# A change to a kernel

A Trainium2 kernel in raw Bass. Each change is traced through the code before it is run; then its result is given, and at the end why.

## The inputs

From the reference program:

~~~python
D_MODEL = 2048
BATCH = 1
SEQ = 256
DEPTH = 2
CHUNK = 64
Q_BLOCK = 128
N_MIXERS = 2
MLA_HEADS = 16
Q_LORA = 512
KV_LORA = 512
NOPE_DIM = 128
ROPE_DIM = 64
V_DIM = 128
ROPE_THETA = 10000.0
SB_HEADS = 16
SB_HEAD_DIM = D_MODEL // SB_HEADS
N_MEM = 256
MEM_HEADS = 4
MEM_HEAD_DIM = 128
D_FF = 5632
CONV_W = 3
EPS = 1e-6
N_A = (DEPTH + 1) // 2
N_B = DEPTH // 2
kernel_name = "hybrid_mla_stickbreaking_convffn_trunk"
_drawn_inputs = setup_inputs
def setup_inputs(seed: int = 0) -> dict:
    key = jax.random.key(seed)
    ks = jax.random.split(key, 24)
    f32 = jnp.float32
    def w(k, shape, fan_in):
        return jax.random.normal(k, shape, f32) * (fan_in ** -0.5)
    def gain(k, shape):
        return 1.0 + 0.01 * jax.random.normal(k, shape, f32)
    D = D_MODEL
    return {
        "x": jax.random.normal(ks[0], (BATCH, SEQ, D), f32),
        "mem": jax.random.normal(ks[1], (BATCH, N_MEM, D), f32),
        "positions": jnp.broadcast_to(jnp.arange(SEQ, dtype=jnp.int32), (BATCH, SEQ)),
        "norm_mix": gain(ks[2], (DEPTH, D)),
        "norm_mem_q": gain(ks[3], (DEPTH, D)),
        "norm_mem_kv": gain(ks[4], (DEPTH, D)),
        "norm_ffn": gain(ks[5], (DEPTH, D)),
        "norm_final": gain(ks[6], (D,)),
        "mla_w_down": w(ks[7], (N_A, D, Q_LORA + KV_LORA + ROPE_DIM), D),
        "mla_q_norm": gain(ks[8], (N_A, Q_LORA)),
        "mla_w_uq": w(ks[9], (N_A, Q_LORA, MLA_HEADS * (NOPE_DIM + ROPE_DIM)), Q_LORA),
        "mla_kv_norm": gain(ks[10], (N_A, KV_LORA)),
        "mla_w_ukv": w(ks[11], (N_A, KV_LORA, MLA_HEADS * (NOPE_DIM + V_DIM)), KV_LORA),
        "mla_w_o": w(ks[12], (N_A, MLA_HEADS * V_DIM, D), MLA_HEADS * V_DIM),
        "sb_w_qkv": w(ks[13], (N_B, D, 3 * SB_HEADS * SB_HEAD_DIM), D),
        "sb_w_o": w(ks[14], (N_B, SB_HEADS * SB_HEAD_DIM, D), SB_HEADS * SB_HEAD_DIM),
        "mem_w_q": w(ks[15], (DEPTH, D, MEM_HEADS * MEM_HEAD_DIM), D),
        "mem_w_kv": w(ks[16], (DEPTH, D, 2 * MEM_HEADS * MEM_HEAD_DIM), D),
        "mem_w_o": w(ks[17], (DEPTH, MEM_HEADS * MEM_HEAD_DIM, D), MEM_HEADS * MEM_HEAD_DIM),
        "ffn_w_in": w(ks[18], (DEPTH, D, 2 * D_FF), D),
        "ffn_conv_w": w(ks[19], (DEPTH, CONV_W, 2 * D_FF), CONV_W),
        "ffn_conv_b": 0.02 * jax.random.normal(ks[20], (DEPTH, 2 * D_FF), f32),
        "ffn_w_out": w(ks[21], (DEPTH, D_FF, D), D_FF),
    }
def setup_inputs(seed=0):
    import zlib
    import numpy as np
    out = dict(_drawn_inputs(seed))
    spreads = {}
    factors = {'norm_mix': 8.0,
     'norm_mem_q': 8.0,
     'norm_mem_kv': 8.0,
     'norm_ffn': 5.396,
     'norm_final': 5.573,
     'mla_q_norm': 8.0,
     'mla_kv_norm': 8.0,
     'ffn_conv_b': 2.817}
    for name, (base, spread) in spreads.items():
        noise = np.random.default_rng([zlib.crc32(name.encode()), seed]).standard_normal(out[name].shape)
        drawn = base * np.exp(spread * noise) if base else spread * noise
        out[name] = __import__('jax').numpy.asarray(drawn.astype(out[name].dtype))
    for name, factor in factors.items():
        out[name] = (out[name] * factor).astype(out[name].dtype)
    return out
~~~

## The kernel

This version passes the check below. Parts that the changes do not touch are left out, as marked.

~~~python
import math
from contextlib import ExitStack
import numpy as np
import concourse.bass as bass
from concourse import mybir
D_MODEL, TOK, DEPTH = 2048, 256, 2
HEADS, HEAD_DIM, ROPE = 16, 128, 64
LORA = 512
MEM_HEADS = 4
D_FF = 5632
EPS = 1e-6
THETA = 10000.0
CHUNK = 64
P = 128
KT = D_MODEL // P
LT = LORA // P
FT = D_FF // P
GROUPS = FT // 4
TWO = 2
UNIT = 1024
RING = 4
AHEAD = RING - 1
PAIRS = HEADS // 2
BIG = -1.0e30
NORMS = ["mix0", "memq0", "memkv0", "ffn0", "mix1", "memq1", "memkv1", "ffn1", "final"]
GAIN = {n: i * KT for i, n in enumerate(NORMS)}
GAIN["cq"] = len(NORMS) * KT
GAIN["ckv"] = GAIN["cq"] + LT
CONV = GAIN["ckv"] + LT
INV_FREQ = CONV + DEPTH * 4 * 2 * FT
# ... lines 31 to 37 stand in the diff
        plan[name] = tuple(at)
        length[name] = units
        for _ in range(units):
            at[1] += chunks
            chunk_end.append(at[1])
        at[0] += units
        at[2] += 0 if in_one_part(name) else tiles
    for layer in range(DEPTH):
# ... lines 46 to 54 left out
        else:
            for p in range(PAIRS):
                phase(f"sq{p}", 4, 2, 2)
                phase(f"sk{p}", 4, 2, 2)
                phase(f"sv{p}", 4, 2, 0)
        phase(f"memk{layer}", 8, 4, 4)
        for g in range(4):
            phase(f"wo{layer}_{g}", 8, 4, 4)
# ... lines 63 to 66 left out
        for g in range(GROUPS):
            phase(f"gate{layer}_{g}", 8, 4, 4)
            phase(f"up{layer}_{g}", 8, 4, 4)
        for g in range(4):
            phase(f"out{layer}_{g}", FT // 2, 4, 4)
    plan["end"] = tuple(at)
    return plan, length, chunk_end
PLAN, PLAN_UNITS, CHUNK_END = stream_plan()
# ... lines 75 to 77 left out
    return next(c for c, (lo, hi) in enumerate(X_LOTS) if lo <= n < hi)
EARLY = {0: [("A", 0), ("A", 1)], 1: [("B", 0), ("A", 2)], 2: [("B", 1), ("A", 3)], 3: [("B", 2), ("B", 3)]}
EARLIER = {0: [("A", 0), ("A", 1), ("B", 0)], 1: [("A", 2), ("A", 3), ("B", 1)], 2: [("B", 2), ("B", 3)]}
SHORT = {0: [("A", 0), ("A", 1), ("B", 0), ("B", 1)], 1: [("A", 2), ("A", 3), ("B", 2), ("B", 3)]}
# ... lines 82 to 87 stand in the diff
        self.it, self.units, self.chunks, self.tiles, self.heads, self.products = it, units, chunks, tiles, heads, products
    def _add(self, base, step):
        return base if self.it is None or step == 0 else self.it * step + base
    def unit(self, n): return self._add(n, self.units)
# ... lines 92 to 98 left out
HERE = At()
def build(nc, stream, x_in, mem_in, pos_in, cols_in, mats_in, masks_in, out):
# ... lines 101 to 103 left out
    with ctx:
        def sb(name, shape, dt=f32):
            return ctx.enter_context(nc.sbuf_tensor(name, shape, dt))
        def sem(name):
            return ctx.enter_context(nc.semaphore(name))
# ... lines 109 to 111 left out
        x = sb("x", [P, KT, TOK])
        h = sb("h", [P, KT, 2 * TOK], f32r)
        act_at = nc.sbuf_base
        act = sb("act", [P, FT, 2 * TOK], f32r)
        HEAD_END = HEADS + 2 * LT
        attn = nc.alloc_sbuf_tensor_at("attn", [P, (FT - HEAD_END) * 2 * TOK], f32, offset=act_at + HEAD_END * 2 * TOK * 4)
        used = [0]
        def part(n):
            used[0] += n
            assert used[0] <= (FT - HEAD_END) * 2 * TOK
# ... lines 122 to 146 left out
        low = sb("low", [P, 2, TOK])
# ... lines 148 to 156 left out
        rstd_x = sb("rstd_x", [P, TOK + 2])
        rstd_m = sb("rstd_m", [P, TOK + 2])
        acc = sb("acc", [P, TOK])
        sq = sb("sq", [P, TOK])
# ... lines 161 to 169 left out
        chunks_done = sem("chunks_done")
        low_copied = sem("low_copied")
        tile_summed = sem("tile_summed")
# ... lines 173 to 208 left out
        conv_ready = sem("conv_ready")
        conv_step = sem("conv_step")
        conv_done = sem("conv_done")
        gate_ready = sem("gate_ready")
# ... lines 213 to 218 stand in the diff
        y_stored, y_pool_stored = sem("y_stored"), sem("y_pool_stored")
        block = ctx.enter_context(nc.Block())
        NORM = {n: i for i, n in enumerate(
            ["mix0", "cq", "ckv", "memkv0", "memq0", "ffn0", "mix1", "memkv1", "memq1", "ffn1", "final"])}
        OP0, n_op = {}, 0
        for name in ("mix0", "cq", "ckv", "memkv0", "memq0", "memv0", "ffn0", "mix1", "memkv1", "memq1", "memv1", "ffn1"):
            OP0[name] = n_op
            n_op += LT if name in ("cq", "ckv") else KT // 2 if name.startswith("memv") else KT
        X0 = {"memq0": 0, "ffn0": KT, "mix1": 2 * KT, "memq1": 3 * KT, "ffn1": 4 * KT, "final": 5 * KT}
# ... lines 228 to 232 left out
        FFN_TILES = 2 * FT
        def norm_width(norm):
            return TOK + 2 if norm in COLUMN_NORMS else TOK
        def half(g):
            return 0 if g % 2 else 4
        EARLY_MEMORY = {(0, 2): (0,), (0, 3): (1, 2), (1, 0): (3,), (1, 1): (4,), (1, 2): (5,), (1, 3): (6, 7)}
        def kept_memory(layer, k):
            first = k < KT // 2
# ... lines 241 to 245 left out
        def chunk_of(phase, unit, j):
            v = PLAN[phase][0] + unit
            before = CHUNK_END[v - 1] if v else 0
            return before + j + 1
        def last_squares(n):
            return (low, tot)[(n - KT + 4) // 2][:, n % 2, :]
# ... lines 252 to 258 left out
        def _(sp):
# ... lines 260 to 271 left out
            for n in range(POOL_TILES, KT, 2):
                sp.wait_ge(y_ready, n - POOL_TILES + 2)
                sp.dma_start(out[n:n + 2, :, :].rearrange("t p n -> p t n"), y_tiles(n)).then_inc(y_stored, 16)
            sp.wait_ge(y_stored, 16 * (KT - POOL_TILES) // 2)
            sp.wait_ge(y_pool_stored, 16 * POOL_TILES // 2)
        @block.gpsimd
        def _(pool):
# ... lines 279 to 283 left out
            def sum_squares(norm, n, count, tile):
# ... lines 285 to 289 left out
                step(nc.gpsimd.tensor_tensor(sq[:, :], tile, tile, ALU.mult))
                if n < count - 1:
                    step(nc.gpsimd.tensor_tensor(acc[:, :], acc[:, :], sq[:, :], ALU.add))
                else:
                    nc.gpsimd.tensor_tensor(acc[:, :], acc[:, :], sq[:, :], ALU.add).then_inc(squares_summed, 1)
            def load_mem(c):
                pool.dma_start(mem_ring[:, c % 2, :, :], mem_in[4 * c:4 * c + 4, :, :].rearrange("t p n -> p t n")).then_inc(mem_landed[c % 2], 16)
            def x_norm(norm, count=KT):
# ... lines 298 to 300 left out
            def mem_norm(layer):
                norm = f"memkv{layer}"
                for c in range(4):
                    pool.wait_ge(mem_landed[c % 2], 16 * mem_loads(layer, 4 * c, False))
                    for t in range(4):
                        sum_squares(norm, 4 * c + t, KT, mem_ring[:, c % 2, t, :])
# ... lines 307 to 309 left out
            for n in range(KT):
                pool.wait_ge(x_landed[x_lot(n)], 16)
                sum_squares("mix0", n, KT, x[:, n, :])
# ... lines 313 to 324 left out
            pool.wait_ge(prod_lo, FT)
# ... lines 326 to 331 left out
            x_norm("final", KT - 4)
            pool.wait_ge(rstd_ready, NORM["final"] + 1)
            for n in range(POOL_TILES):
                pool.wait_ge(final_gained, n + 1)
                nc.gpsimd.tensor_tensor(y_tile(n), tmp[:, n * TOK:(n + 1) * TOK], rstd_x[:, 0:TOK], ALU.mult).then_inc(y_pool, 1)
        @block.scalar
        def _(a):
            def split(v, at=HERE):
                if v >= N_UNITS:
                    return
                s = v % RING
                a.wait_ge(w_in[s], at.ring(16 * (v // RING + 1)))
                if v >= RING:
                    a.wait_ge(chunks_done, at.chunk(CHUNK_END[v - RING]))
                nc.scalar.activation(w_hi[:, s, :], w_raw[:, s, :], ACT.Copy).then_inc(hi_split, 1)
            def take_low(t, bank, chunk, at=HERE):
                a.wait_ge(chunks_done, at.chunk(chunk))
                if t >= 2:
                    a.wait_ge(tile_summed, at.tile(t - 1))
                nc.scalar.activation(low[:, t % 2, :], banks[bank][:, TOK:2 * TOK], ACT.Copy).then_inc(low_copied, 1)
# ... lines 352 to 359 left out
            def x_hi(norm, n):
                a.wait_ge(x_ready, X0[norm] + n + 1)
                if norm != "final":
                    operand_hi(h[:, n, 0:TOK], x[:, n, :], GAIN[norm] + n)
                elif n < POOL_TILES:
                    nc.scalar.activation(tmp[:, n * TOK:(n + 1) * TOK], x[:, n, :], ACT.Identity,
                                         scale=cols[:, GAIN[norm] + n:GAIN[norm] + n + 1], bias=0.0).then_inc(final_gained, 1)
                elif n >= KT - 4:
                    nc.scalar.activation(last_squares(n), x[:, n, :], ACT.Square).then_inc(last_squared, 1)
            def residual_side(phase, norm, g, bank0, places):
                _, _, t0 = PLAN[phase]
# ... lines 371 to 377 stand in the diff
                        else:
                            x_hi(norm, 4 * g + j)
                return side
            def exps(s, segs, scale, bank, at=HERE, to=probs, behind=0):
# ... lines 382 to 398 left out
            a.dma_start(cols[:, 0:KT], cols_in[:, 0:KT]).then_inc(gain_landed, 16)
            a.preload_act_table_set("natural_log_exp_and_others")
            a.wait_ge(gain_landed, 16)
            for v in range(AHEAD):
# ... lines 403 to 405 left out
                split(v)
            v0 = PLAN["cq"][0]
            for l in range(8):
                split(v0 + l + AHEAD)
                if l == 2:
                    a.dma_start(rope_a.bitcast(i32), pos_in).then_inc(pos_landed, 16)
                    a.dma_start(mats[:, :, :], mats_in).then_inc(consts_landed, 16)
                    a.dma_start(cols[:, KT:N_COLS], cols_in[:, KT:N_COLS]).then_inc(consts_landed, 16)
                    a.dma_start(masks[:, :], masks_in).then_inc(consts_landed, 16)
                for n in (2 * l + 6, 2 * l + 7):
                    if n < KT:
# ... lines 417 to 419 left out
            v0, _, t0 = PLAN["ckv"]
            for l in range(8):
                split(v0 + l + AHEAD)
                if l == 0:
                    root("mix0", rstd_x[:, :])
# ... lines 425 to 434 left out
            for l in range(2):
                split(v0 + l + AHEAD)
# ... lines 437 to 442 left out
            def mla_stage(p, at, attend):
# ... lines 444 to 447 left out
                def early_memory(i):
                    if at is HERE:
                        for k in EARLY_MEMORY.get((p, i), ()):
                            mem_hi(0, k)
                split(v0 + AHEAD, at)
                early_memory(0)
                split(v0 + 1 + AHEAD, at)
# ... lines 455 to 459 left out
                split(v0 + 2 + AHEAD, at)
# ... lines 461 to 464 left out
                split(v0 + 3 + AHEAD, at)
# ... lines 466 to 535 left out
            def projections(layer):
                norm = f"memq{layer}"
                for g in range(4):
                    phase = f"wo{layer}_{g}"
                    v0 = PLAN[phase][0]
                    side = residual_side(f"wo{layer}_{g - 1}", norm, g - 1, half(g - 1), EARLY) if g else None
                    for l in range(8):
                        split(v0 + l + AHEAD)
                        if g == 0 and l == 0:
                            root(f"memkv{layer}", rstd_m[:, :])
                        if g == 0 and l < 4:
                            take_low(PLAN[f"memk{layer}"][2] + l, l, chunk_of(f"memk{layer}", 7, l))
                        if side:
                            side(l)
                v0 = PLAN[f"memq{layer}"][0]
                again = [k for k in range(KT) if kept_memory(layer, k)[2]]
                side = residual_side(f"wo{layer}_3", norm, 3, half(3), EARLY)
                for l in range(8):
                    split(v0 + l + AHEAD)
                    side(l)
# ... lines 556 to 559 left out
                for l in range(8):
                    split(PLAN[f"memv{layer}"][0] + l + AHEAD)
                    if l == 0:
                        root(norm, rstd_x[:, :])
# ... lines 564 to 569 left out
                split(PLAN[f"memo{layer}_0"][0] + AHEAD)
                for i in range(MEM_HEADS):
                    head_hi(o0 + i, act[:, i, 0:TOK], half(4) + 3 - i % 2)
                split(PLAN[f"memo{layer}_0"][0] + 1 + AHEAD)
                for g in range(1, 4):
                    side = residual_side(f"memo{layer}_{g - 1}", f"ffn{layer}", g - 1, half(g), SHORT)
                    for l in range(2):
                        split(PLAN[f"memo{layer}_{g}"][0] + l + AHEAD)
                        side(l)
            def ffn(layer):
                last_norm = "mix1" if layer == 0 else "final"
                c0 = CONV + layer * 4 * FFN_TILES
                n0 = layer * FFN_TILES
                p0 = layer * FT
# ... lines 584 to 588 left out
                def tile_side(is_up, g, at, it):
                    phase = f"{'up' if is_up else 'gate'}{layer}_{g}"
                    t0 = PLAN[phase][2]
                    first = n0 + 8 * g + 4 * is_up
                    def linear(j):
                        n = first + j
                        a.wait_ge(u_ready, at.tile(n + 1))
                        nc.scalar.activation(conv[:, j % 2, :], u_ext[:, j % 2, 2:TOK + 2], ACT.Identity,
                                             scale=conv_col(2, 4 * g + j + is_up * FT, it),
                                             bias=conv_col(3, 4 * g + j + is_up * FT, it)).then_inc(conv_ready, 1)
# ... lines 599 to 608 left out
                    def take(j):
                        take_low(t0 + j, half(1 + is_up) + j, chunk_of(phase, 7, j), at)
                    steps = {"take": take, "taps": linear, "finish": finish}
                    def side(l):
                        for kind, j in FFN_STEPS.get(l, ()):
                            steps[kind](j)
                    return side
                def stage(phase, n_units, side, at=HERE):
                    for l in range(n_units):
                        split(PLAN[phase][0] + l + AHEAD, at)
                        side(l)
                stage(f"gate{layer}_0", 8, residual_side(f"memo{layer}_3", f"ffn{layer}", 3, half(4), EARLY))
                root(f"ffn{layer}", rstd_x[:, :])
                a.preload_act_table_set("silu_and_others")
                with a.Fori(0, (GROUPS - 1) // TWO) as it:
                    at = At(it, units=TWO * 16, chunks=TWO * 64, tiles=TWO * 8, products=TWO * 4)
                    for g in range(TWO):
                        stage(f"up{layer}_{g}", 8, tile_side(0, g, at, it), at)
                        stage(f"gate{layer}_{g + 1}", 8, tile_side(1, g, at, it), at)
                stage(f"up{layer}_{GROUPS - 1}", 8, tile_side(0, GROUPS - 1, HERE, None))
# ... lines 629 to 635 stand in the diff
            mla_stage(1, HERE, True)
            with a.Fori(0, PAIRS // 2 - 1) as it:
                at = At(it, units=8, chunks=14, tiles=10, heads=4)
                mla_stage(2, at, True)
# ... lines 640 to 643 left out
            stick_stage(0, HERE, residual_side("out0_3", "mix1", 3, half(4), EARLIER), False)
# ... lines 645 to 652 left out
            side = residual_side("out1_3", "final", 3, half(4), EARLY)
            for l in range(4):
                side(l)
            root("final", rstd_x[:, :])
# ... lines 657 to 660 left out
        def _(dve):
            def split(v, at=HERE):
                if v >= N_UNITS:
                    return
                s = v % RING
                dve.wait_ge(hi_split, at.unit(v + 1))
                nc.vector.tensor_tensor(w_lo[:, s, :], w_raw[:, s, :], w_hi[:, s, :], ALU.subtract).then_inc(lo_split, 1)
            def take_sum(t, bank, at=HERE):
                dve.wait_ge(low_copied, at.tile(t + 1))
                nc.vector.tensor_tensor(tot[:, t % 2, :], low[:, t % 2, :], banks[bank][:, 0:TOK], ALU.add).then_inc(tile_summed, 1)
                dve.wait_ge(tile_summed, at.tile(t + 1))
                return tot[:, t % 2, :]
            def whole(phase, unit, j, bank, at=HERE):
                dve.wait_ge(chunks_done, at.chunk(chunk_of(phase, unit, j)))
                return banks[bank][:, 0:TOK]
            def times_rstd(dst, src, rstd, scale=None):
                if scale is None:
                    return nc.vector.tensor_tensor(dst, src, rstd[:, 0:TOK], ALU.mult)
                return nc.vector.scalar_tensor_tensor(dst, src, scale, rstd[:, 0:TOK], ALU.mult, ALU.mult)
# ... lines 680 to 682 left out
            def x_lo(norm, n):
                if norm != "final":
                    operand_lo(h[:, n, TOK:2 * TOK], x[:, n, :], GAIN[norm] + n, h[:, n, 0:TOK], OP0[norm] + n)
            def find_rstd(norm, dst, bank, ratio=1.0):
                i, w = NORM[norm], norm_width(norm)
                v, t, dst = norm_v[:, 0:w], norm_t[:, 0:w], dst[:, 0:w]
                dve.wait_ge(stat_done, i + 1)
                nc.vector.tensor_scalar(v, banks[bank][:, 0:w], ratio, EPS, ALU.mult, ALU.add).then_inc(mean_ready, 1)
                dve.wait_ge(root_ready, i + 1)
                nc.vector.scalar_tensor_tensor(t, dst, -0.5, dst, ALU.mult, ALU.mult).then_inc(newton, 1)
                dve.wait_ge(newton, 2 * i + 1)
                nc.vector.tensor_tensor(t, t, v, ALU.mult).then_inc(newton, 1)
                dve.wait_ge(newton, 2 * i + 2)
                nc.vector.scalar_tensor_tensor(dst, t, 1.5, dst, ALU.add, ALU.mult).then_inc(rstd_ready, 1)
                dve.wait_ge(rstd_ready, i + 1)
            def residual_side(phase, norm, g, bank0, places):
                t0 = PLAN[phase][2]
                def side(l, kinds="AB"):
                    for kind, j in places.get(l, ()):
                        n = 4 * g + j
                        if kind not in kinds:
                            continue
# ... lines 705 to 710 stand in the diff
                        elif norm != "final":
                            x_lo(norm, 4 * g + j)
                return side
            def store_v(dst, bank0, width, rstd, phase, unit, at=HERE, col=0):
                dve.wait_ge(chunks_done, at.chunk(chunk_of(phase, unit, 1)))
                for t in range(2):
                    ins = nc.vector.tensor_scalar(dst(t), banks[bank0 + t][:, col:col + width], rstd[:, TOK + t:TOK + t + 1], None, ALU.mult)
# ... lines 718 to 745 left out
            def rope_angle():
# ... lines 747 to 754 left out
                link(nc.vector.tensor_scalar(rope_a, rope_b, 1.0 / turn, shift, ALU.mult, ALU.add))
                link(nc.vector.tensor_scalar(rope_a, rope_a, shift, None, ALU.subtract))
                link(nc.vector.scalar_tensor_tensor(rope_b, rope_a, -part1, rope_b, ALU.mult, ALU.add))
                link(nc.vector.scalar_tensor_tensor(rope_b, rope_a, -part2, rope_b, ALU.mult, ALU.add))
                link(nc.vector.scalar_tensor_tensor(rope_b, rope_a, -part3, rope_b, ALU.mult, ALU.add))
                nc.vector.tensor_scalar(rope_a, rope_b, math.pi * (1 - 1e-7), -math.pi * (1 - 1e-7), ALU.min, ALU.max).then_inc(angle_ready, 1)
            def rope_cos():
                dve.wait_ge(trig_ready, 1)
                link(nc.vector.tensor_tensor(cos, cos, cos, ALU.mult))
                link(nc.vector.tensor_scalar(cos, cos, -2.0, 1.0, ALU.mult, ALU.add))
            def rotate(n, dsts, bank, at=HERE):
# ... lines 766 to 769 left out
                for rows, dst in dsts:
                    ins = nc.vector.tensor_tensor(dst, rope_b[rows, :], q_rot[rows, :], ALU.add)
# ... lines 772 to 776 left out
            for v in range(AHEAD):
                for n in (2 * v, 2 * v + 1):
                    first_lo(n)
                split(v)
            for l in range(8):
                split(PLAN["cq"][0] + l + AHEAD)
                for n in (2 * l + 6, 2 * l + 7):
                    if n < KT:
                        first_lo(n)
            dve.wait_ge(consts_landed, 48)
            for l in range(8):
                split(PLAN["ckv"][0] + l + AHEAD)
                if l == 0:
                    find_rstd("mix0", rstd_x[:, :], 7)
                if l < 4:
                    times_rstd(latent[:, l, :], whole("cq", 7, l, l), rstd_x).then_inc(latent_ready, 1)
# ... lines 793 to 799 left out
            for l in range(2):
                split(PLAN["krope"][0] + l + AHEAD)
                for n in (2 * l, 2 * l + 1):
                    times_rstd(latent[:, LT + n, :], whole("ckv", 7, n, 4 + n), rstd_x).then_inc(latent_ready, 1)
# ... lines 804 to 810 left out
            def mla_stage(p, at, attend):
# ... lines 812 to 819 left out
                if p == 0:
                    times_rstd(rope_a, whole("krope", 1, 0, 2), rstd_x).then_inc(rope_in, 1)
                split(v0 + AHEAD, at)
                early_memory(0)
                if attend:
                    row_tops(s, SEGS, SOFT, 4, at)
                    times_rstd(rope_a, whole(f"r{p}", 0, 0, 7, at), rstd_q).then_inc(rope_in, 1)
                split(v0 + 1 + AHEAD, at)
                early_memory(1)
                if p == 0:
# ... lines 830 to 832 left out
                    times_rstd(rope_a, whole("r0", 0, 0, 4), rstd_q).then_inc(rope_in, 1)
# ... lines 834 to 837 left out
                times_rstd(q_sb[:, e, 0, :], whole(f"q{p}", 0, 0, qb, at), rstd_q).then_inc(scaled, 1)
                if attend:
                    row_tops(s + 1, SEGS, SOFT, 4, at)
                times_rstd(q_sb[:, e, 1, :], whole(f"q{p}", 0, 1, qb + 1, at), rstd_q).then_inc(scaled, 1)
# ... lines 842 to 849 left out
                for j in range(2):
                    times_rstd(k_sb[:, e, j, :], whole(f"k{p}", 0, j, kb + j, at), rstd_kv).then_inc(scaled, 1)
# ... lines 852 to 861 left out
            def stick_softplus(b, at):
                dve.wait_ge(stick_act, at.product(4 * b + 3))
                nc.vector.scalar_tensor_tensor(sb_sp, banks[STICK_Z][:, 0:384], 0.0, sb_w, ALU.max, ALU.add).then_inc(stick_sp, 1)
                dve.wait_ge(sp_hi_ready, at.head(b + 1))
                nc.vector.tensor_tensor(sp_lo, sb_sp, sp_hi, ALU.subtract).then_inc(sp_split, 1)
            def stick_stage(p, at, side, attend):
# ... lines 868 to 871 left out
                for l in range(12):
# ... lines 873 to 876 left out
                    if l in (4, 5):
                        j = l - 4
                        times_rstd(q_sb[:, e, j, :], take_sum(PLAN[f"sq{p}"][2] + j, qb + j, at), rstd_x, 1.0 / math.sqrt(HEAD_DIM)).then_inc(scaled, 1)
                    if l in (8, 9):
                        j = l - 8
                        times_rstd(k_sb[:, e, j, :], take_sum(PLAN[f"sk{p}"][2] + j, kb + j, at), rstd_x).then_inc(scaled, 1)
# ... lines 883 to 913 left out
            def projections(layer):
                norm = f"memq{layer}"
                for g in range(4):
                    side = residual_side(f"wo{layer}_{g - 1}", norm, g - 1, half(g - 1), EARLY) if g else None
                    for l in range(8):
# ... lines 919 to 921 left out
                        if g == 0 and l < 4:
                            times_rstd(mem_k[:, l, :], take_sum(PLAN[f"memk{layer}"][2] + l, l), rstd_m).then_inc(scaled, 1)
                        if side:
                            side(l)
                side = residual_side(f"wo{layer}_3", norm, 3, half(3), EARLY)
                again = [k for k in range(KT) if kept_memory(layer, k)[2]]
                for l in range(8):
                    split(PLAN[f"memq{layer}"][0] + l + AHEAD)
                    side(l)
# ... lines 931 to 934 left out
                for l in range(8):
# ... lines 936 to 938 left out
                    split(PLAN[f"memv{layer}"][0] + l + AHEAD)
                    if l == 0:
                        find_rstd(norm, rstd_x[:, :], half(3) + 3)
                    if l < 2:
                        for j in (2 * l, 2 * l + 1):
                            times_rstd(q_sb[:, j // 2, j % 2, :], whole(f"memq{layer}", 7, j, half(4) + j), rstd_x).then_inc(scaled, 1)
# ... lines 945 to 949 left out
                for i in range(MEM_HEADS):
                    head_lo(o0 + i, act[:, i, TOK:2 * TOK], act[:, i, 0:TOK], half(4) + 3 - i % 2)
                    if i == 1:
                        split(PLAN[f"memo{layer}_0"][0] + AHEAD)
                split(PLAN[f"memo{layer}_0"][0] + 1 + AHEAD)
                for g in range(1, 4):
                    side = residual_side(f"memo{layer}_{g - 1}", f"ffn{layer}", g - 1, half(g), SHORT)
                    for l in range(2):
                        side(l, "A")
                        split(PLAN[f"memo{layer}_{g}"][0] + l + AHEAD)
                        side(l, "B")
            def ffn(layer):
                last_norm = "mix1" if layer == 0 else "final"
                c0 = CONV + layer * 4 * FFN_TILES
                n0, p0 = layer * FFN_TILES, layer * FT
# ... lines 965 to 969 left out
                def tile_side(is_up, g, at, it):
                    t0 = PLAN[f"{'up' if is_up else 'gate'}{layer}_{g}"][2]
                    first = n0 + 8 * g + 4 * is_up
                    def taps(j):
                        n, c = first + j, 4 * g + j + is_up * FT
                        dve.wait_ge(conv_ready, at.tile(n + 1))
                        nc.vector.scalar_tensor_tensor(conv[:, j % 2, :], u_ext[:, j % 2, 1:TOK + 1], conv_col(1, c, it),
                                                       conv[:, j % 2, :], ALU.mult, ALU.add).then_inc(conv_step, 1)
                        dve.wait_ge(conv_step, at.tile(n + 1))
                        nc.vector.scalar_tensor_tensor(conv[:, j % 2, :], u_ext[:, j % 2, 0:TOK], conv_col(0, c, it),
                                                       conv[:, j % 2, :], ALU.mult, ALU.add).then_inc(conv_done, 1)
# ... lines 981 to 993 left out
                    def take(j):
                        times_rstd(u_ext[:, j % 2, 2:TOK + 2], take_sum(t0 + j, half(1 + is_up) + j, at), rstd_x).then_inc(u_ready, 1)
                    steps = {"take": take, "taps": taps, "finish": finish}
                    def side(l):
                        for kind, j in FFN_STEPS.get(l, ()):
                            steps[kind](j)
                    return side
                def stage(phase, n_units, side, at=HERE):
                    for l in range(n_units):
                        split(PLAN[phase][0] + l + AHEAD, at)
                        side(l)
                stage(f"gate{layer}_0", 8, residual_side(f"memo{layer}_3", f"ffn{layer}", 3, half(4), EARLY))
                find_rstd(f"ffn{layer}", rstd_x[:, :], half(4) + 3)
                nc.vector.memset(u_ext[:, :, 0:2], 0.0).then_inc(pads_zero, 1)
                dve.wait_ge(pads_zero, layer + 1)
                with dve.Fori(0, (GROUPS - 1) // TWO) as it:
                    at = At(it, units=TWO * 16, chunks=TWO * 64, tiles=TWO * 8, products=TWO * 4)
                    for g in range(TWO):
                        stage(f"up{layer}_{g}", 8, tile_side(0, g, at, it), at)
                        stage(f"gate{layer}_{g + 1}", 8, tile_side(1, g, at, it), at)
# ... lines 1014 to 1020 stand in the diff
            mla_stage(1, HERE, True)
            with dve.Fori(0, PAIRS // 2 - 1) as it:
                at = At(it, units=8, chunks=14, tiles=10, heads=4)
                mla_stage(2, at, True)
# ... lines 1025 to 1028 left out
            stick_stage(0, HERE, residual_side("out0_3", "mix1", 3, half(4), EARLIER), False)
# ... lines 1030 to 1032 left out
                stick_stage(2, at, no_side, True)
                stick_stage(3, at, no_side, True)
            memory(1, stick_tail(), {})
            projections(1)
            ffn(1)
# ... lines 1038 to 1044 stand in the diff
        @block.tensor
        def _(pe):
            mm = nc.tensor.matmul
            def unit(v, ks, width, bank_of, operand, first, last, free=None, at=HERE, parts=2):
                s = v % RING
                pe.wait_ge(lo_split, at.unit(v + 1))
                for j in range(width // P):
                    if first and free:
                        free(j)
                    bank = banks[bank_of(j)]
                    for i, k in enumerate(ks):
                        c = i * width + j * P
                        a = operand(k)
                        if parts == 2:
                            mm(bank[:, :], w_hi[:, s, c:c + P], a, start=first and i == 0, stop=False)
                        else:
                            mm(bank[:, 0:TOK], w_hi[:, s, c:c + P], a[:, 0:TOK], start=first and i == 0, stop=False)
                            mm(bank[:, 0:TOK], w_hi[:, s, c:c + P], a[:, TOK:2 * TOK], start=False, stop=False)
                    for i, k in enumerate(ks):
                        c = i * width + j * P
                        a = operand(k)
                        ins = mm(bank[:, 0:TOK], w_lo[:, s, c:c + P], a[:, 0:TOK], start=False, stop=last and i == len(ks) - 1)
                    ins.then_inc(chunks_done, 1)
            def token_unit(v, ks, width, bank0, operand, first, last, free=None, at=HERE):
                s = v % RING
                pe.wait_ge(lo_split, at.unit(v + 1))
                if first and free:
                    free()
                for t in range(2):
                    bank = banks[bank0 + t][:, 0:width]
                    for i, k in enumerate(ks):
                        a = operand(k)
# ... lines 1077 to 1083 left out
            def from_act(k): return act[:, k, :]
            def from_cq(k): return act[:, HEADS + k, :]
            def from_ckv(k): return act[:, HEADS + LT + k, :]
            def stat(norm, bank, more=()):
                pe.wait_ge(squares_summed, NORM[norm] + 1)
                b = banks[bank]
                ins = mm(b[:, 0:TOK], ONES_MEAN, acc[:, :], start=True, stop=not more)
                for i, tile in enumerate(more):
                    pe.wait_ge(last_squared, i + 1)
                    ins = mm(b[:, 0:TOK], ONES_MEAN, tile, start=False, stop=i == len(more) - 1)
                if norm in COLUMN_NORMS:
                    for t in range(2):
                        ins = mm(b[:, TOK + t:TOK + t + 1], acc[:, t * P:(t + 1) * P], ONES_MEAN[:, 0:1], start=False, stop=True, skip_group_check=True)
                ins.then_inc(stat_done, 1)
            def summed(t, at=HERE):
                pe.wait_ge(tile_summed, at.tile(t + 1))
            def group(phase, ks_total, bank0, operand, free, ready=None, after=None, at=HERE, parts=2):
                v0 = PLAN[phase][0]
                n = ks_total // 2
                for l in range(n):
                    if ready:
                        ready(2 * l + 1)
                    unit(v0 + l, (2 * l, 2 * l + 1), 4 * P, lambda j: bank0 + j, operand, l == 0, l == n - 1, free, at, parts)
                    if after:
                        after(l)
            def norm_ready(norm):
                return lambda k: pe.wait_ge(op_lo, OP0[norm] + k + 1)
            def mla_scores(s, e, i, at):
                b = banks[4]
                if s:
# ... lines 1114 to 1127 left out
            def weigh_values(o, bank, v_of, first, second, cols2, ready, at=HERE, behind=0):
                ready()
# ... lines 1130 to 1141 left out
            def mla_stage(p, at, attend):
# ... lines 1143 to 1154 left out
                unit(v0, latents, P, lambda j: 7 if p else 4, from_cq, True, True, free_r, at, 1)
# ... lines 1156 to 1159 left out
                def free_q(j):
                    if p:
                        pe.wait_ge(scaled, at.scaled(4 * p + j - 1))
                    elif j == 1:
                        pe.wait_ge(mean_ready, NORM["cq"] + 1)
                unit(v0 + 1, latents, 2 * P, lambda j: qb + j, from_cq, True, True, free_q, at, 1)
                if p == 0:
                    rot(0, 5)
                    stat("ckv", 6)
# ... lines 1169 to 1173 left out
                def free_k(j):
                    if p:
                        pe.wait_ge(v_stored, at.pair(p))
                    elif j == 0:
# ... lines 1178 to 1180 left out
                unit(v0 + 2, latents, 2 * P, lambda j: kb + j, from_ckv, True, True, free_k, at, 1)
# ... lines 1182 to 1229 left out
            def stick_stage(p, at, attend):
# ... lines 1231 to 1245 left out
                for l in range(12):
# ... lines 1247 to 1256 left out
                    if p == 0 and l == 3:
                        pe.wait_ge(x_ready, X0["mix1"] + KT)
# ... lines 1259 to 1276 left out
            def memory(layer, tail, free_low, v_count):
                v0 = PLAN[f"memk{layer}"][0]
                def free(j):
# ... lines 1280 to 1290 left out
                stat(f"memkv{layer}", half(0) + 3)
            def memo_taken(layer, g):
                return lambda j: pe.wait_ge(x_ready, X0[f"ffn{layer}"] + 4 * g + j + 1)
            def projections(layer):
                mem_t = PLAN[f"memk{layer}"][2]
                o_first = O0[f"mix{layer}"]
                for g in range(4):
                    t0 = PLAN[f"wo{layer}_{g}"][2]
                    def free(j, g=g, t0=t0):
# ... lines 1300 to 1304 left out
                        elif g == 1:
                            summed(mem_t + j)
                        else:
                            summed(t0 + j - 8)
                    def heads_ready(k):
                        pe.wait_ge(o_lo, o_first + k + 1)
                    group(f"wo{layer}_{g}", HEADS, half(g), from_act, free, heads_ready if g == 0 else None)
                t2, t3 = PLAN[f"wo{layer}_2"][2], PLAN[f"wo{layer}_3"][2]
                def query_stat(l):
                    if l == 7:
                        summed(t3 + 3)
                        stat(f"memq{layer}", half(3) + 3)
                group(f"memq{layer}", KT, half(4), from_h, lambda j: summed(t2 + j), norm_ready(f"memq{layer}"), query_stat, parts=1)
# ... lines 1318 to 1339 left out
                for l in range(8):
# ... lines 1341 to 1343 left out
                    token_unit(v0 + l, (2 * l, 2 * l + 1), 4 * P, half(3), lambda k: kept_memory(layer, k)[1], l == 0, l == 7,
                               lambda: summed(t3 + 1))
                    for piece, i in beside.get(l, ()):
# ... lines 1347 to 1349 left out
                def free_first(j):
                    if j == 0:
                        pe.wait_ge(v_stored, values_stored + 2)
                    elif j == 3:
# ... lines 1354 to 1356 left out
                unit(v0, (0, 1), 4 * P, lambda j: half(5) + j, from_act, True, False, free_first, parts=1)
                pe.wait_ge(o_lo, o0 + MEM_HEADS)
                unit(v0 + 1, (2, 3), 4 * P, lambda j: half(5) + j, from_act, False, True, parts=1)
                for g in range(1, 4):
                    group(f"memo{layer}_{g}", MEM_HEADS, half(g + 1), from_act,
                          memo_taken(layer, g - 2) if g > 1 else None, parts=1)
            def ffn(layer):
                def free_of(phase):
                    t0 = PLAN[phase][2]
                    return lambda j, at=HERE: summed(t0 + j - 8, at)
                def ffn_stat(l):
                    if l == 6:
                        memo_taken(layer, 3)(3)
                        stat(f"ffn{layer}", half(4) + 3)
                group(f"gate{layer}_0", KT, half(1), from_h, memo_taken(layer, 2), norm_ready(f"ffn{layer}"), ffn_stat)
                pe.wait_ge(mean_ready, NORM[f"ffn{layer}"] + 1)
                with pe.Fori(0, (GROUPS - 1) // TWO) as it:
                    at = At(it, units=TWO * 16, chunks=TWO * 64, tiles=TWO * 8, products=TWO * 4)
                    for g in range(TWO):
                        free_up, free_gate = free_of(f"up{layer}_{g}"), free_of(f"gate{layer}_{g + 1}")
                        group(f"up{layer}_{g}", KT, half(2), from_h, lambda j: free_up(j, at), at=at)
# ... lines 1378 to 1386 stand in the diff
            def free_ckv(j):
                if j == 3:
                    pe.wait_ge(mean_ready, 1)
            group("ckv", KT, 4, from_h, free_ckv, parts=1)
            v0 = PLAN["krope"][0]
            stat("cq", 1)
            for l in range(2):
                unit(v0 + l, tuple(range(8 * l, 8 * l + 8)), P, lambda j: 2, from_h, l == 0, l == 1,
                     lambda j: pe.wait_ge(latent_ready, 3), parts=1)
# ... lines 1396 to 1406 left out
            with pe.Fori(0, PAIRS // 2 - 1) as it:
                at = At(it, units=24, chunks=48, tiles=8, heads=4, products=16)
                stick_stage(2, at, True)
                stick_stage(3, at, True)
# ... lines 1411 to 1418 stand in the diff
    return w.transpose(0, 2, 1, 3).reshape(tiles // ks, P, ks * width)
def weight_stream(w):
    units = []
    for layer in range(DEPTH):
# ... lines 1423 to 1456 left out
    for layer in range(DEPTH):
        rows += [w["norm_mix"][layer], w["norm_mem_q"][layer], w["norm_mem_kv"][layer], w["norm_ffn"][layer]]
    rows += [w["norm_final"], w["mla_q_norm"][0], w["mla_kv_norm"][0]]
    for layer in range(DEPTH):
# ... lines 1461 to 1467 left out
        half = i % ROPE < ROPE // 2
# ... lines 1469 to 1480 left out
def kernel(**inputs):
# ... lines 1482 to 1485 left out
    arrays = {
        "stream": weight_stream(w),
        "x_in": np.ascontiguousarray(w["x"][0].T.reshape(KT, P, TOK)),
        "mem_in": np.ascontiguousarray(w["mem"][0].T.reshape(KT, P, TOK)),
# ... lines 1490 to 1495 left out
    args = [nc.dram_tensor(n, a.shape, mybir.dt.from_np(a.dtype), kind="ExternalInput").ap() for n, a in arrays.items()]
    out = nc.dram_tensor("out", (KT, P, TOK), mybir.dt.float32, kind="ExternalOutput").ap()
# ... lines 1498 to 1501 left out
~~~

## The check

Each version is built for the chip and then run in the instruction-level simulator with its race detector on. The run must end, and the outputs must be finite and agree with the reference within bounds. A version can fail by a data race, a semaphore race, a deadlock, NaN or inf, wrong values, a read of memory that it has not written, or a refusal by the build. The simulator fills memory that was never written with NaN and refuses most reads of bytes that still belong to an earlier tile.

## Change 1, to the kernel above

~~~diff
--- before.py
+++ after.py
@@ -31,7 +31,10 @@
 N_COLS = INV_FREQ + 1
 def in_one_part(phase):
     return phase[:4] not in ("memk", "gate") and phase[:2] not in ("wo", "up", "sq", "sk") and \
-        (phase[:3] != "out" or phase[-2:] == "_3")
+        (phase[:3] != "out" or phase == "out0_3")
+LAST_WHOLE = 3
+def two_sums(phase):
+    return phase == "out1_3"
 def stream_plan():
     plan, length, at, chunk_end = {}, {}, [0, 0, 0], []
     def phase(name, units, chunks, tiles):
@@ -82,6 +85,7 @@
 FFN_STEPS = {0: [("take", 0)], 1: [("taps", 0), ("take", 1)], 2: [("finish", 0), ("taps", 1)],
              3: [("finish", 1), ("take", 2)], 4: [("taps", 2), ("take", 3)], 5: [("finish", 2), ("taps", 3)],
              6: [("finish", 3)]}
+FIRST_SUM = {0: (0, 1), 1: (2,), 2: (3,)}
 COLUMN_NORMS = ("ckv", "memkv0", "mix1", "memkv1")
 class At:
     def __init__(self, it=None, units=0, chunks=0, tiles=0, heads=0, products=0):
@@ -213,6 +217,7 @@
         prod_ready = sem("prod_ready")
         prod_hi, prod_lo = sem("prod_hi"), sem("prod_lo")
         pads_zero = sem("pads_zero")
+        first_added = sem("first_added")
         final_gained = sem("final_gained")
         last_squared = sem("last_squared")
         y_ready, y_pool = sem("y_ready"), sem("y_pool")
@@ -371,7 +376,7 @@
                 last = PLAN_UNITS[phase] - 1
                 def side(l):
                     for kind, j in places.get(l, ()):
-                        if kind == "A" and in_one_part(phase):
+                        if kind == "A" and (in_one_part(phase) or two_sums(phase)):
                             continue
                         if kind == "A":
                             take_low(t0 + j, bank0 + j, chunk_of(phase, last, j))
@@ -629,7 +634,14 @@
                 a.preload_act_table_set("natural_log_exp_and_others")
                 stage(f"out{layer}_0", FT // 2, tile_side(1, GROUPS - 1, HERE, None))
                 for g in range(1, 4):
-                    stage(f"out{layer}_{g}", FT // 2, residual_side(f"out{layer}_{g - 1}", last_norm, g - 1, half(g), EARLY))
+                    phase, side = f"out{layer}_{g}", residual_side(f"out{layer}_{g - 1}", last_norm, g - 1, half(g), EARLY)
+                    n, (v0, _, t0) = FT // 2, PLAN[phase]
+                    for l in range(n):
+                        split(v0 + l + AHEAD)
+                        side(l)
+                        if two_sums(phase):
+                            for j in FIRST_SUM.get(l - (n - LAST_WHOLE), ()):
+                                take_low(t0 + j, half(g + 1) + j, chunk_of(phase, n - LAST_WHOLE - 1, j))
             def no_side(l):
                 pass
             mla_stage(0, HERE, False)
@@ -705,6 +717,9 @@
                         if kind == "A":
                             if in_one_part(phase):
                                 total_tile = whole(phase, PLAN_UNITS[phase] - 1, j, bank0 + j)
+                            elif two_sums(phase):
+                                dve.wait_ge(first_added, j + 1)
+                                total_tile = whole(phase, PLAN_UNITS[phase] - 1, j, half(g) + j)
                             else:
                                 total_tile = take_sum(t0 + j, bank0 + j)
                             nc.vector.tensor_tensor(x[:, n, :], x[:, n, :], total_tile, ALU.add).then_inc(x_ready, 1)
@@ -1014,7 +1029,15 @@
                 stage(f"up{layer}_{GROUPS - 1}", 8, tile_side(0, GROUPS - 1, HERE, None))
                 stage(f"out{layer}_0", FT // 2, tile_side(1, GROUPS - 1, HERE, None))
                 for g in range(1, 4):
-                    stage(f"out{layer}_{g}", FT // 2, residual_side(f"out{layer}_{g - 1}", last_norm, g - 1, half(g), EARLY))
+                    phase, side = f"out{layer}_{g}", residual_side(f"out{layer}_{g - 1}", last_norm, g - 1, half(g), EARLY)
+                    n, (v0, _, t0) = FT // 2, PLAN[phase]
+                    for l in range(n):
+                        split(v0 + l + AHEAD)
+                        side(l)
+                        if two_sums(phase):
+                            for j in FIRST_SUM.get(l - (n - LAST_WHOLE), ()):
+                                first_sum = take_sum(t0 + j, half(g + 1) + j)
+                                nc.vector.tensor_tensor(x[:, 4 * g + j, :], x[:, 4 * g + j, :], first_sum, ALU.add).then_inc(first_added, 1)
             def no_side(l):
                 pass
             mla_stage(0, HERE, False)
@@ -1038,7 +1061,7 @@
             side = residual_side("out1_3", "final", 3, half(4), EARLY)
             for l in range(4):
                 side(l)
-            find_rstd("final", rstd_x[:, :], half(3) + 3)
+            find_rstd("final", rstd_x[:, :], half(4) + 3)
             for n in range(POOL_TILES, KT):
                 nc.vector.scalar_tensor_tensor(y_tile(n), x[:, n, :], cols[:, GAIN["final"] + n:GAIN["final"] + n + 1],
                                                rstd_x[:, 0:TOK], ALU.mult, ALU.mult).then_inc(y_ready, 1)
@@ -1378,9 +1401,17 @@
                         group(f"gate{layer}_{g + 1}", KT, half(1), from_h, lambda j: free_gate(j, at), at=at)
                 group(f"up{layer}_{GROUPS - 1}", KT, half(2), from_h, free_of(f"up{layer}_{GROUPS - 1}"))
                 for g in range(4):
+                    phase = f"out{layer}_{g}"
                     ready = (lambda k: pe.wait_ge(prod_lo, layer * FT + k + 1)) if g == 0 else None
-                    group(f"out{layer}_{g}", FT, half(g + 1), from_act, free_of(f"out{layer}_{g}"), ready,
-                          parts=1 if in_one_part(f"out{layer}_{g}") else 2)
+                    if two_sums(phase):
+                        v0, n = PLAN[phase][0], FT // 2
+                        m = n - LAST_WHOLE
+                        for l in range(m):
+                            unit(v0 + l, (2 * l, 2 * l + 1), 4 * P, lambda j: half(g + 1) + j, from_act, l == 0, l == m - 1, free_of(phase))
+                        for l in range(m, n):
+                            unit(v0 + l, (2 * l, 2 * l + 1), 4 * P, lambda j: half(g) + j, from_act, l == m, l == n - 1, parts=1)
+                    else:
+                        group(phase, FT, half(g + 1), from_act, free_of(phase), ready, parts=1 if in_one_part(phase) else 2)
             group("cq", KT, 0, from_h, None, norm_ready("mix0"), parts=1)
             pe.wait_ge(consts_landed, 48)
             stat("mix0", 7)
@@ -1411,8 +1442,8 @@
             memory(1, stick_tail(), lambda j: summed(PLAN[f"sk{PAIRS - 1}"][2] + j), V0["mix1"] + PAIRS)
             projections(1)
             ffn(1)
-            summed(PLAN["out1_2"][2] + 3)
-            stat("final", half(3) + 3, [last_squares(n) for n in range(KT - 4, KT)])
+            pe.wait_ge(first_added, 4)
+            stat("final", half(4) + 3, [last_squares(n) for n in range(KT - 4, KT)])
 def units_of(w, ks, n0, width):
     tiles = w.shape[0] // P
     w = w.reshape(tiles // ks, ks, P, w.shape[1])[:, :, :, n0:n0 + width]
~~~

### Trace

1. Hunks in order.
- `in_one_part`, `LAST_WHOLE`, `two_sums`: "out1_3" leaves the one-part set, so `phase(...)` gives it 4 tile numbers.
- `FIRST_SUM`: a step table over l - 19.
- `first_added`: one new semaphore.
- ACT `residual_side`: skips "A" for out1_3.
- ACT ffn loop: adds `take_low` for out1_3, on `low` and banks half(4)+j.
- DVE `residual_side`: for out1_3, waits for `first_added` and reads banks half(3)+j.
- DVE ffn loop: adds `take_sum` and an add into x[12+j], incrementing `first_added`.
- DVE `find_rstd("final")`: bank 3 becomes bank 7.
- PE ffn: out1_3 is split into units 0..18 (two parts, banks 4..7) and 19..21 (one part, banks 0..3).
- PE tail: wait on `first_added` 4, with `stat` in bank 7.

2. Numbers. FT = 44, n = 22, m = 19. `half` gives 0 for odd and 4 for even, so half(4) = 4 and half(3) = 0. out1_2 accumulates in half(3) = 0..3 and out1_1 in 4..7.

3. Does the new tile count disturb other waits? `at[2]` grows only after out1_3's own entry, and only "end" follows that phase. Its t0 still equals out1_2's t0 + 4. Chunks stay at 4 per unit, so every `chunks_done` threshold is unchanged.

4. PE unit 0 of out1_3 writes banks 4..7 over out1_1's sums. `free_of(phase)` waits for `summed(t0 + j - 8)`, which is out1_1's tile j. That threshold covers the ACT read too, because `take_sum` waited for `low_copied`. The lambda has a default `at=HERE`, so `free(j)` is a legal call.

5. Operands of units 0..18. With parts=2, `mm(bank[:, :], w_hi..., a)` uses the 512-wide act tile: hi into columns 0..255, lo into 256..511. Then w_lo × hi goes into 0..255. The two halves must be added, and `take_low` plus `take_sum` do that. The first matmul has start at l = 0, i = 0; stop falls on l = 18. The product tiles were all awaited in g = 0 through `prod_lo`.

6. Units 19..21 write banks 0..3 with no `free`. Can ACT or DVE still be reading out1_2's sums there? Those reads are in `residual_side("out1_2", ...)` at l = 0..2 of the out1_3 stage. Unit 19 waits for `lo_split` ≥ v0+20. That increment is from DVE's `split(v0+19)`, issued at l = 16, after `take_sum` for j = 3 has passed `dve.wait_ge(tile_summed, ...)`. ScalarE's and VectorE's queues are strict FIFO by the Trainium skill's PSUM page, and the in-line wait settles completion of the PSUM reads as well. ACT's read reaches DVE through `low_copied`. The chain closes without a `free`.

7. Does unit 19 start its accumulation properly? `first` is l == m, so start=True at i = 0 on bank[:, 0:TOK] clears the old bits of that bank. No other group is open there: out1_2 was complete when its sums were read. Stop comes at l = 21.

8. ACT's added reads. At l = 19: j = 0, 1; at l = 20: j = 2; at l = 21: j = 3. `chunk_of(phase, 18, j)` is the chunk that finishes bank 4+j in unit 18. Thereafter PE writes only banks 0..3 until the final stat, so there is no PE collision on 4..7. Between ACT and DVE on bank 4+j, `take_sum` waits for `low_copied` t+1; ACT's next copy reads a different bank.

9. `low` and `tot` slots. The out1_2 tiles occupy numbers t0-4..t0-1, all taken by l = 3 on both engines, so t0+j continues the sequence. `take_low` waits for `tile_summed` ≥ t-1, which frees low[t%2]. `tot` slot reuse: the j = 2 write follows the j = 0 add in DVE order, and the `tile_summed` wait for j = 1 comes after that add's issue, behind an in-order completion. No overwrite remains.

10. Could this hang? For l ≥ 19, v0+l+3 ≥ N_UNITS, so `split` returns at once. Splits for v0+21 were issued at l = 18, before ACT waits for unit 18's chunks. Of PE's work, ACT's split of v0+21 needs only CHUNK_END of v0+17. PE units 19..21 need nothing from the new sums. ACT's copy j = 2 needs `tile_summed` t0+1, which DVE gives after copy 0. No cycle forms.

11. In-place x[12+j]. The first add needs all ffn1 norm readers of x to have finished: Pool squares precede the stat and DVE's `find_rstd("ffn1")`; ACT's operands precede the h tiles, which PE consumed. The second add reads x after `dve.wait_ge(first_added, j + 1)`, so the same-engine read-after-write has its semaphore. Both adds are VectorE with partition 0 operands, the second with one PSUM input; legal.

12. Second totals: `whole(phase, 21, j, half(g) + j)` with g = 3 gives bank j and the chunk that finishes it. PE may be in bank j+1 meanwhile, a different bank. Columns 256..511 of banks 0..3 are stale out1_2 data, but `whole` reads only 0:TOK, and parts=1 put every product there.

13. `last_squares` now shares `low` and `tot` with live sums. n = 12, 13 go to low[0], low[1], and n = 14, 15 to tot[0], tot[1]. ACT writes each after `x_ready` for n. Before DVE increments `x_ready` for n = 12 it has passed `take_sum` for j = 3, so `low` is free. For `tot`, the printed phases with tiles add 4 or 2+2, so t0 is even and tot[0] was last read by the j = 2 add, tot[1] by j = 3. The waits on `first_added` ≥ 3 and ≥ 4 precede `x_ready` for n = 14 and n = 15. The tightest overlap found, and it is covered.

14. Final stat in bank 7. Its last readers are ACT's copy and DVE's sum for j = 3, both before `first_added` = 4. PE waits for exactly that, then `start=True` on columns 0:256. `find_rstd` reads half(4)+3 = 7, matching. The removed `summed(out1_2 + 3)` guarded bank 3, no longer the stat's bank. `x_ready` is still incremented once per tile, so Pool, which takes 12 tiles, sees unchanged counts.

15. Names: `phase`, `n`, `v0` and `t0` are rebound in ffn after the printed closures, which hold their own. `first_added` is incremented only by DVE, in order, with waits at 1..4. Host lines that might use `in_one_part` are left out.

16. Weighing: no fault was met. The arithmetic is the same sum in another grouping, with lo products kept in all 22 units. The riskiest new access is unit 19's unguarded write of banks 0..3, closed by `pe.wait_ge(lo_split, at.unit(v + 1))` through DVE's queue order; next is the reuse of `tot`, closed by `dve.wait_ge(first_added, j + 1)`. The version is expected to pass.

Verdict before the run: it passes the check (chance of passing: 89 in 100).

### Result

The version passed the check.

## Why change 1 passed

A near version failed with a data race:

~~~text
PsumBankConflict: PSUM bank conflict (core 0): Activation READ(bank4) and the earlier PE WRITE(bank4) both use PSUM bank 4, partitions 0-31, and nothing orders them: the earlier instruction is PE instruction #6633 and engine Activation is only synchronized with PE instructions through #6627.
Prior Instruction I-13359 :  PE Matmult out=[dt.float32@bank4_set:[[512, 128], [1, 256]]] in=[dt.float32r@act_set+19968:[[22528, 128], [1, 256]], dt.float32r@w_lo_set+3584:[[4096, 128], [1, 128]]] start_tensor_calc=False stop_tensor_calc=False tile_size=(128, 128) tile_position=(0, 0)  update:S[chunks_done]++1
[cut]
~~~

From that version to this one (the hunks that bear on the fault; 7 others are left out):

~~~diff
--- before.py
+++ after.py
@@ -31,8 +31,9 @@
 N_COLS = INV_FREQ + 1
 def in_one_part(phase):
-    return phase[:4] not in ("memk", "gate") and phase[:2] not in ("wo", "up", "sq", "sk") and phase[:3] != "out"
+    return phase[:4] not in ("memk", "gate") and phase[:2] not in ("wo", "up", "sq", "sk") and \
+        (phase[:3] != "out" or phase == "out0_3")
 LAST_WHOLE = 3
-def low_early(phase):
-    return phase[:3] == "out" and phase[-2:] == "_3"
+def two_sums(phase):
+    return phase == "out1_3"
 def stream_plan():
     plan, length, at, chunk_end = {}, {}, [0, 0, 0], []
@@ -637,7 +640,6 @@
                         split(v0 + l + AHEAD)
                         side(l)
-                        i = l - (n - LAST_WHOLE)
-                        if low_early(phase) and i >= 0:
-                            for j in ((0, 1), (2,), (3,))[i]:
+                        if two_sums(phase):
+                            for j in FIRST_SUM.get(l - (n - LAST_WHOLE), ()):
                                 take_low(t0 + j, half(g + 1) + j, chunk_of(phase, n - LAST_WHOLE - 1, j))
             def no_side(l):
@@ -717,8 +716,9 @@
                             continue
                         if kind == "A":
-                            if low_early(phase):
-                                dve.wait_ge(tile_summed, t0 + j + 1)
-                            if in_one_part(phase) or low_early(phase):
+                            if in_one_part(phase):
                                 total_tile = whole(phase, PLAN_UNITS[phase] - 1, j, bank0 + j)
+                            elif two_sums(phase):
+                                dve.wait_ge(first_added, j + 1)
+                                total_tile = whole(phase, PLAN_UNITS[phase] - 1, j, half(g) + j)
                             else:
                                 total_tile = take_sum(t0 + j, bank0 + j)
@@ -1127,6 +1127,5 @@
                     if ready:
                         ready(2 * l + 1)
-                    whole = parts == 1 or low_early(phase) and l >= n - LAST_WHOLE
-                    unit(v0 + l, (2 * l, 2 * l + 1), 4 * P, lambda j: bank0 + j, operand, l == 0, l == n - 1, free, at, 1 if whole else 2)
+                    unit(v0 + l, (2 * l, 2 * l + 1), 4 * P, lambda j: bank0 + j, operand, l == 0, l == n - 1, free, at, parts)
                     if after:
                         after(l)
@@ -1403,7 +1402,15 @@
                 group(f"up{layer}_{GROUPS - 1}", KT, half(2), from_h, free_of(f"up{layer}_{GROUPS - 1}"))
                 for g in range(4):
+                    phase = f"out{layer}_{g}"
                     ready = (lambda k: pe.wait_ge(prod_lo, layer * FT + k + 1)) if g == 0 else None
-                    group(f"out{layer}_{g}", FT, half(g + 1), from_act, free_of(f"out{layer}_{g}"), ready,
-                          parts=1 if in_one_part(f"out{layer}_{g}") else 2)
+                    if two_sums(phase):
+                        v0, n = PLAN[phase][0], FT // 2
+                        m = n - LAST_WHOLE
+                        for l in range(m):
+                            unit(v0 + l, (2 * l, 2 * l + 1), 4 * P, lambda j: half(g + 1) + j, from_act, l == 0, l == m - 1, free_of(phase))
+                        for l in range(m, n):
+                            unit(v0 + l, (2 * l, 2 * l + 1), 4 * P, lambda j: half(g) + j, from_act, l == m, l == n - 1, parts=1)
+                    else:
+                        group(phase, FT, half(g + 1), from_act, free_of(phase), ready, parts=1 if in_one_part(phase) else 2)
             group("cq", KT, 0, from_h, None, norm_ready("mix0"), parts=1)
             pe.wait_ge(consts_landed, 48)
~~~

The likeliest break is ACT's early copy, `take_low(t0 + j, half(g + 1) + j, chunk_of(phase, n - LAST_WHOLE - 1, j))`. Of PE's work it waits only for unit 18's chunk j (its other wait, on `tile_summed`, is for DVE), then reads bank 4+j while PE goes on. In this version units 19 to 21 take `lambda j: half(g) + j`, banks 0 to 3, so unit 18 is the last of the phase to write banks 4 to 7.

The near version kept all 22 units on `bank0 + j`. Its message names a PE write of bank 4 reading `act_set+19968`. 19968 / 512 = 39, so k = 39 and l = 19. `w_lo_set+3584` is slot 3, offset 512: i = 1, j = 0. That is the last matmul of unit 19's first chunk. The other party is likely the copy for j = 0. ACT's order reached #6627, six matmuls earlier, likely the end of unit 18. That fits layer 0, where `split(v0 + l + AHEAD)` at l = 19 waits for unit 18's last chunk. `low_early` covered both layers. `two_sums` leaves layer 0 with no early copy, and layer 1 with separate banks.

The Trainium skill's PSUM page decides it: ACT and PE must not touch one bank and quadrant together, disjoint columns included. The message enforces the same rule.

The trace in hindsight. The forecast was right. Step 8 decided it: after unit 18 PE writes only banks 0 to 3 until the final stat, which is what the near version lacked. Step 6 closed the price of that choice, the unguarded write over out1_2's sums: unit 19 needs `lo_split` of v0+20, issued at l = 16, after the sums taken by l = 3. Step 13's even t0 rests partly on phases in left-out lines, and step 15 leaves unseen uses of `in_one_part` open; the pass settles both for the simulator, as well as the doubts over `tot` reuse and over a hang in step 10. A run on the chip: not run.

To carry over. When an engine begins to read a PSUM accumulator before its phase ends, list every later matmul into that bank, whatever its columns. Against the bank conflict, either they go to another bank or quadrant, whose old readers must then be shown finished, or they must wait for the read.
